# A change to a kernel

A Trainium2 kernel in Tile. Each change is traced through the code before it is run; then its result is given, and at the end why.

## The inputs

From the reference program:

~~~python
D_MODEL = 1024
BATCH = 1
SEQ = 512
DEPTH = 1
DEC_BATCH = 8
DEC_SEQ = 4
PAST_LEN = 4096
PAGE_SIZE = 128
MIX_WIDTH = D_MODEL
RET_WIDTH = MIX_WIDTH // 2
CONV_WIDTH = MIX_WIDTH - RET_WIDTH
RET_HEADS = 4
RET_DK = RET_WIDTH // RET_HEADS
RET_DV = RET_WIDTH // RET_HEADS
RET_CHUNK = 128
ROPE_BASE = 10000.0
CONV_K = 31
IN_WIDTH = 4 * RET_WIDTH + 2 * CONV_WIDTH
PEER_HEADS = 8
N_KEYS = 128
N_EXPERTS = N_KEYS * N_KEYS
PEER_DQ = 256
PEER_TOPK = 16
PEER_BLOCK = 128
ALPHA = (2.0 * DEPTH) ** 0.25
BETA = (8.0 * DEPTH) ** -0.25
LN_EPS = 1e-5
kernel_name = "hymba_retnet_conformer_peer_step"
_drawn_inputs = setup_inputs
def setup_inputs(seed: int = 0) -> dict:
    key = jax.random.key(seed)
    ks = jax.random.split(key, 24)
    def nrm(k, shape, scale):
        return jax.random.normal(k, shape, jnp.float32) * scale
    s_in = D_MODEL ** -0.5
    w_in = jnp.concatenate([
        nrm(ks[0], (DEPTH, D_MODEL, RET_WIDTH), s_in),
        nrm(ks[1], (DEPTH, D_MODEL, RET_WIDTH), s_in),
        nrm(ks[2], (DEPTH, D_MODEL, RET_WIDTH), s_in * BETA),
        nrm(ks[3], (DEPTH, D_MODEL, RET_WIDTH), s_in),
        nrm(ks[4], (DEPTH, D_MODEL, CONV_WIDTH), s_in),
        nrm(ks[5], (DEPTH, D_MODEL, CONV_WIDTH), s_in),
    ], axis=-1)
    return {
        "x_prompt": nrm(ks[6], (BATCH, SEQ, D_MODEL), 1.0),
        "x_sample": nrm(ks[7], (DEC_BATCH, DEC_SEQ, D_MODEL), 1.0),
        "state_retention": nrm(ks[8], (DEPTH, DEC_BATCH, RET_HEADS, RET_DK, RET_DV), 0.3),
        "cache_conv": nrm(ks[9], (DEPTH, DEC_BATCH, CONV_K - 1, CONV_WIDTH), 0.5),
        "w_in": w_in,
        "b_in": nrm(ks[10], (DEPTH, IN_WIDTH), 0.02),
        "dw_kernel": nrm(ks[11], (DEPTH, CONV_K, CONV_WIDTH), CONV_K ** -0.5),
        "dw_bias": nrm(ks[12], (DEPTH, CONV_WIDTH), 0.02),
        "conv_ln_g": 1.0 + nrm(ks[13], (DEPTH, CONV_WIDTH), 0.02),
        "conv_ln_b": nrm(ks[14], (DEPTH, CONV_WIDTH), 0.02),
        "w_out": nrm(ks[15], (DEPTH, MIX_WIDTH, D_MODEL), MIX_WIDTH ** -0.5 * BETA),
        "ln1_g": 1.0 + nrm(ks[16], (DEPTH, D_MODEL), 0.02),
        "ln1_b": nrm(ks[17], (DEPTH, D_MODEL), 0.02),
        "w_query": nrm(ks[18], (DEPTH, D_MODEL, PEER_HEADS * PEER_DQ), s_in),
        "sub_keys_1": nrm(ks[19], (DEPTH, PEER_HEADS, N_KEYS, PEER_DQ // 2), (PEER_DQ // 2) ** -0.5),
        "sub_keys_2": nrm(ks[20], (DEPTH, PEER_HEADS, N_KEYS, PEER_DQ // 2), (PEER_DQ // 2) ** -0.5),
        "peer_u": nrm(ks[21], (DEPTH, N_EXPERTS, D_MODEL), s_in),
        "peer_v": nrm(ks[22], (DEPTH, N_EXPERTS, D_MODEL), BETA * PEER_HEADS ** -0.5),
        "ln2_g": 1.0 + nrm(ks[23], (DEPTH, D_MODEL), 0.02),
        "ln2_b": nrm(jax.random.fold_in(key, 99), (DEPTH, D_MODEL), 0.02),
    }
def setup_inputs(seed=0):
    import zlib
    import numpy as np
    out = dict(_drawn_inputs(seed))
    spreads = {}
    factors = {'dw_bias': 4.716,
     'conv_ln_g': 18.189,
     'conv_ln_b': 35.664,
     'ln2_g': 23.428,
     'ln2_b': 23.394}
    for name, (base, spread) in spreads.items():
        noise = np.random.default_rng([zlib.crc32(name.encode()), seed]).standard_normal(out[name].shape)
        drawn = base * np.exp(spread * noise) if base else spread * noise
        out[name] = __import__('jax').numpy.asarray(drawn.astype(out[name].dtype))
    for name, factor in factors.items():
        out[name] = (out[name] * factor).astype(out[name].dtype)
    return out
~~~

## The kernel

This version passes the check below. Parts that the changes do not touch are left out, as marked.

~~~python
from contextlib import ExitStack
import numpy as np
import concourse.bass as bass
import concourse.tile as tile
from concourse import mybir
from concourse._compat import with_exitstack
F32 = mybir.dt.float32
F32R = mybir.dt.float32r
BF = mybir.dt.bfloat16
HF = mybir.dt.float16
I32 = mybir.dt.int32
U32 = mybir.dt.uint32
I16 = mybir.dt.int16
AF = mybir.ActivationFunctionType
OP = mybir.AluOpType
AX = mybir.AxisListType
PSUM = bass.MemoryType.PSUM
D = 1024
NP, NS = 512, 32
NT = NP + NS
SB, SQ = 8, 4
H, DH, C = 4, 128, 128
CW, CK = 512, 31
PH, NK, TK = 8, 128, 16
PAST = 4096
ALPHA = 2.0 ** 0.25
EPS = 1e-5
NR = NT - 128
NG2 = NS + 128
ND = NR - NG2
TB = 8
GS = 2.0 ** 13
KX = 48
K5 = 40
K4 = (56, 120)
UV = 4
FREE = 8
TB_AT = (31, 40, 56, 80)
SECOND = 34
TURN = (90, 92)
S_AT = 8
GATED = 116
EG = (32, 20, 44, 32)
E0S = (0, 32, 52, 96)
ROWS = [(a, TK // (a + 1)) for a in range(TK)]
NCAND = sum(n for _, n in ROWS)
def _consts():
    f = np.float32
    parts = {}
    pos = np.concatenate([np.arange(128), PAST + np.tile(np.arange(SQ), SB), np.arange(128, NP)]).astype(f)
    inv = (f(10000.0) ** (-np.arange(0, DH, 2, dtype=f) / f(DH))).astype(f)
    ang = (pos[None, :] * inv[:, None]).astype(f)
    cos, sin = np.cos(ang).astype(f), np.sin(ang).astype(f)
    parts["cos"] = np.concatenate([cos, cos], 0)
    parts["sin"] = np.concatenate([-sin, sin], 0)
    lg = np.log(1.0 - 2.0 ** (-5.0 - np.arange(H)))
    i = np.arange(C)
    mp = (i[:, None] <= i[None, :])[:, None, :] * (DH ** -0.5) * np.exp(-(i + 1.0)[:, None] * lg)[:, :, None]
    parts["mask_p"] = mp.reshape(128, -1)
    s = np.arange(NS)
    si, sb = s % SQ, s // SQ
    ms = ((sb[:, None] == sb[None, :]) & (si[:, None] <= si[None, :]))[:, None, :] * (DH ** -0.5)
    ms = ms * np.exp(-(si + 1.0)[:, None] * lg)[:, :, None]
    parts["mask_s"] = np.zeros((H, NS, H, NS))
    for h in range(H):
        parts["mask_s"][h, :, h] = ms[:, h]
    parts["mask_s"] = parts["mask_s"].reshape(128, -1)
    parts["kc_p"] = (DH ** -0.5) * np.exp((C - 1.0 - i)[:, None] * lg)
    parts["gq_p"] = np.exp((i + 1.0)[:, None] * lg)
    parts["gq2_p"] = np.exp(2 * (i + 1.0)[:, None] * lg)
    for n, v in (("kc_s", (DH ** -0.5) * np.exp((SQ - 1.0 - si)[:, None] * lg)),
                 ("gq_s", np.exp((si + 1.0)[:, None] * lg)), ("gq2_s", np.exp(2 * (si + 1.0)[:, None] * lg))):
        parts[n] = v.T.reshape(128, 1)
    parts["blk"] = np.tile((sb[:, None] == np.arange(SB)[None, :]) * 1.0, (H, 1))
    parts["ident"] = np.eye(128)
    parts["onesm"] = np.full((128, 128), 1.0 / CW)
    parts["eye32"] = np.tile(np.eye(32), (4, 1))
    late = ("ident",)
    off, arr = {}, []
    for part in (0, 1):
        names = [n for n in parts if (n in late) == bool(part)]
        cols = 0
        for n in names:
            off[n] = (part, cols, parts[n].shape[1])
            cols += parts[n].shape[1]
        arr.append(np.concatenate([parts[n].astype(f) for n in names], 1))
    return arr, off
(CONST, CONST2), COFF = _consts()
GAMMA = [1.0 - 2.0 ** (-5.0 - h) for h in range(H)]
@with_exitstack
def tile_step(ctx: ExitStack, tc: tile.TileContext, a, o):
    nc = tc.nc
    V, S, T, G = nc.vector, nc.scalar, nc.tensor, nc.gpsimd
    per = ctx.enter_context(tc.tile_pool(name="per", bufs=1))
    gp = ctx.enter_context(tc.tile_pool(name="gp", bufs=3))
    gw = ctx.enter_context(tc.tile_pool(name="gw", bufs=3))
    wps, right = ExitStack(), ExitStack()
    wp = wps.enter_context(tc.tile_pool(name="wp", bufs=4, side="right", reuse_waits="tile"))
    first = ExitStack()
    sel = [first.enter_context(tc.tile_pool(name="sel", bufs=2, side="right"))]
    scratch = [sel[0]]
    dr = ctx.enter_context(tc.tile_pool(name="dr", bufs=1, space=bass.MemoryType.DRAM))
    front = ExitStack()
    gx = front.enter_context(tc.tile_pool(name="gx", bufs=1, reuse_waits="tile"))
    fe = front.enter_context(tc.tile_pool(name="fe", bufs=1, reuse_waits="tile"))
    wk = front.enter_context(tc.tile_pool(name="wk", bufs=2, reuse_waits="tile"))
    ps = front.enter_context(tc.tile_pool(name="ps", bufs=5, space=PSUM, reuse_waits="tile"))
    ps0 = front.enter_context(tc.tile_pool(name="ps0", bufs=3, space=PSUM, reuse_waits="tile"))
# ... lines 109 to 111 left out
    def mmps():
        turn[0] += 1
        return banks[turn[0] % len(banks)].tile([128, 512], F32, name="mm")
    xt_v = a["xT"]
    lead2 = gp.tile([128, 2048], F32, name="g")
    xT0 = lead2[:, 0:8 * 160].rearrange("p (k t) -> p k t", k=8)
    cst = [fe.tile([128, CONST.shape[1]], F32, name="cst"), per.tile([128, CONST2.shape[1]], F32, name="cst2")]
    def cc(n):
        part, c, w = COFF[n]
        return cst[part][:, c:c + w]
    cols = per.tile([128, 24 + 12 + 4 * CK], F32, name="cols")
# ... lines 123 to 125 left out
    def load_w(view, c0, places=(), after=None):
        ws = []
        for q in range(2):
            w = wp.tile([128, 8, 256], F32, name="w") if not places or places[q] is None else places[q]
            load = nc.sync.dma_start(w, view[c0 // 256 + q])
            if after is not None:
                behind(load, after)
            ws.append(w)
        return ws
    def load_win(blk):
        return load_w(a["w_in"], blk * 512)
    blk = fe.tile([128, 8 * (NR - NS) + 8 * NR], F32, name="blk")
# ... lines 138 to 146 left out
    def bc_row(name, src, n, pool=per, q=nc.scalar, after=None):
        t = pool.tile([128, n], F32, name=name)
        load = q.dma_start(t, bass.AP(tensor=src.tensor, offset=src.offset, ap=[[0, 128], [1, n]]))
        if after is not None:
            (await_ if q is nc.gpsimd else behind)(load, after)
        return t
    ln = []
    def shared():
        return per.tile([128, 2 * D], F32, name="ln")
    def norm_rows(which, after=None):
        t = shared()
        ln[:] = [t[:, 0:D], t[:, D:]]
        for half, part in zip(ln, "gb"):
            src = a[f"{which}_{part}"]
            load = nc.gpsimd.dma_start(half, bass.AP(tensor=src.tensor, offset=src.offset, ap=[[0, 128], [1, D]]))
            if after is not None:
                await_(load, after)
    ident, onesm = cc("ident"), cc("onesm")
    def behind(ins, other):
        tc.add_manual_dep(ins.ins, other.ins.name, mybir.DependencyInfo(
            mybir.DependencyClass.NoSync, mybir.DependencyReason.DATA), reason="order")
    def await_(ins, other):
        tc.add_manual_dep(ins.ins, other.ins.name, mybir.DependencyInfo(
            mybir.DependencyClass.Sync, mybir.DependencyReason.DATA), reason="order")
    def small(name, shape, dt=F32, bufs=2):
        return wk.tile(shape, dt, name=name, bufs=bufs)
    iot = per.tile([128, NK, 2], HF, name="iot")
    flat = iot.rearrange("p k b -> p (k b)")
    V.memset(flat, 1.0)
    def keep_busy(k, bank, after=None):
        for _ in range(k):
            mm = T.matmul(bank[:, 0:256], flat[:, 0:128], flat, start=True, stop=True, skip_group_check=True)
            if after is not None:
                behind(mm, after)
    row = per.tile([128, NK], BF, name="row")
    G.iota(row, pattern=[[1, NK]], base=0, channel_multiplier=0, allow_small_or_imprecise_dtypes=True)
    unit_k = per.tile([128, 2], F32, name="unit_k")
    G.memset(unit_k[:, 0:1], 1.0)
    G.memset(unit_k[:, 1:2], float(NK))
    mhalf = per.tile([128, 1], F32, name="mhalf")
    G.memset(mhalf, -0.5)
    eps_c = per.tile([128, 1], F32, name="eps_c")
    G.memset(eps_c, EPS)
    def rsqrt(dst, var):
        G.tensor_scalar(dst, var, EPS, None, op0=OP.add)
        G.tensor_tensor(dst, dst, mhalf[:dst.shape[0]].to_broadcast(list(dst.shape)), op=OP.pow)
    def pick(name, shape, dt=F32, bufs=2):
        return sel[0].tile(shape, dt, name=name, bufs=bufs if len(sel) < 2 else 1)
    u_p = fe.tile([128, 4, CK + NP], F32, name="u_p")
    G.memset(u_p[:, :, 0:CK - 1], 0.0)
    G.memset(u_p[:, :, CK - 1 + NP:], 0.0)
    dwt = fe.tile([128, 4, 4, 8], F32, name="dwt")
# ... lines 199 to 203 left out
    u_s = fe.tile([128, 4, SB, CK - 1 + SQ], F32, name="u_s")
    Rst = fe.tile([128, H, DH], F32, name="Rst")
    def project(w, m, xT, c0, n):
        p = mmps()
        if "begun" not in steps:
            steps["begun"] = True
            keep_busy(24, p)
        for k in range(8):
            T.matmul(p[:, :n], w[m // 2][:, k, (m % 2) * 128:(m % 2 + 1) * 128], xT[:, k, c0:c0 + n],
                     start=(k == 0), stop=(k == 7))
        return p[:, :n]
    def rope(w, blk, xT, n, col0, outs):
        for h in range(H):
            p = project(w, h, xT, 0, n)
            b = b_col[:, blk * 4 + h:blk * 4 + h + 1]
            B = small("ropeB", [128, 416], bufs=1)[:, :n]
            for to, of in ((slice(0, 64), slice(64, 128)), (slice(64, 128), slice(0, 64))):
                ins = S.activation(B[to], p[of], AF.Identity, bias=b[of])
            for c0, c1, dst in outs:
                V.scalar_tensor_tensor(dst[:, h], p[:, c0:c1], b, cc("cos")[:, col0 + c0:col0 + c1], op0=OP.add,
# ... lines 224 to 228 left out
    def glu(wcg, wca, xT, n, p0, s0=None, ms=range(4)):
        first = None
        for m in ms:
            p = project(wcg, m, xT, 0, n)
            sg = small("sg", [128, 416], bufs=1)
            ins = S.activation(sg[:, :n], p, AF.Sigmoid, bias=b_col[:, 20 + m:21 + m])
            first = first or ins
            p = project(wca, m, xT, 0, n)
            bca = b_col[:, 16 + m:17 + m]
            L = n if s0 is None else s0
            V.scalar_tensor_tensor(u_p[:, m, CK - 1 + p0:CK - 1 + p0 + L], p[:, 0:L], bca, sg[:, 0:L],
                                   op0=OP.add, op1=OP.mult)
            if s0 is not None:
                c = slice(s0, s0 + NS)
                V.scalar_tensor_tensor(u_s[:, m, :, CK - 1:], p[:, c].rearrange("p (b i) -> p b i", b=SB), bca,
                                       sg[:, c].rearrange("p (b i) -> p b i", b=SB), op0=OP.add, op1=OP.mult)
        return first
    def silu_gate(w, xT, n, outs, table):
        for m in range(4):
            p = project(w, m, xT, 0, n)
            b = b_col[:, 12 + m:13 + m]
            if table:
                for c0, c1, dst in outs:
                    S.activation(dst[:, m], p[:, c0:c1], AF.Silu, bias=b)
                continue
            sg = small("sg", [128, 416], bufs=1)
            S.activation(sg[:, :n], p, AF.Sigmoid, bias=b)
            for c0, c1, dst in outs:
                V.scalar_tensor_tensor(dst[:, m], p[:, c0:c1], b, sg[:, c0:c1], op0=OP.add, op1=OP.mult)
    def conv(y, L, p0):
        for m in range(4):
            S.activation(y[:, m], u_p[:, m, p0:p0 + L], AF.Identity, bias=dwb[:, m:m + 1], scale=dw[:, m, 0:1])
            for k in range(1, CK):
                V.scalar_tensor_tensor(y[:, m], u_p[:, m, p0 + k:p0 + k + L], dw[:, m, k:k + 1], y[:, m],
                                       op0=OP.mult, op1=OP.add)
    def tap_rows(m, L, p0, place):
        w = L + CK - 3
        rows = place[:, 0:4 * w].rearrange("p (g t) -> p g t", g=4)
        for g in range(4):
            for j in range(4):
                S.activation(rows[j * 32:j * 32 + 32, g], u_p[g * 32:g * 32 + 32, m, p0 + j:p0 + j + w], AF.Copy)
        taps = small("taps", [128, 32, 32], bufs=1)
        V.tensor_tensor(taps, cc("eye32").unsqueeze(1).to_broadcast([128, 32, 32]),
                        dwt[:, m].rearrange("p g k -> p (g k)").unsqueeze(2).to_broadcast([128, 32, 32]), op=OP.mult)
        return rows, taps.rearrange("p (g k) c -> p g k c", g=4)
    def conv_taps(y, m, L, rows, taps):
        p = mmps()
        for k in range(8):
            for g in range(4):
                T.matmul(p[g * 32:g * 32 + 32, :L], taps[:, g, k], rows[:, g, 4 * k:4 * k + L], start=(k == 0),
                         stop=(k == 7))
            if k % 2:
                yield
        S.activation(y[:, m], p[:, :L], AF.Identity, bias=dwb[:, m:m + 1])
    def conv_s(y, after):
        yp = y.rearrange("p m (b i) -> p m b i", b=SB)
        for k in range(CK):
            w = dw[:, :, k].unsqueeze(2).unsqueeze(3).to_broadcast([128, 4, SB, SQ])
            if k == 0:
                behind(G.tensor_tensor(yp, u_s[:, :, :, 0:SQ], w, op=OP.mult), after)
                G.tensor_tensor(y, y, dwb.unsqueeze(2).to_broadcast([128, 4, NS]), op=OP.add)
                continue
            t = small("tap_s", [128, 4, SB, SQ], bufs=1)
            G.tensor_tensor(t, u_s[:, :, :, k:k + SQ], w, op=OP.mult)
            G.tensor_add(yp, yp, t)
    def conv_norm(y, n):
# ... lines 295 to 303 left out
        rs = small("ropeB", [128, 416], bufs=1)
        S.activation(rs[:, :n], pv[:, :n], AF.Sqrt, bias=eps_c)
        V.reciprocal(rs[:, :n], rs[:, :n])
        for m in range(4):
            last = V.tensor_mul(y[:, m, :n], y[:, m, :n], rs[:, :n])
            S.activation(y[:, m, :n], y[:, m, :n], AF.Silu, bias=cg_b[:, m:m + 1], scale=cg_g[:, m:m + 1])
        return last
    bv = [None]
    def project_v(w, xT, c0, v=None):
        p = mmps()
        for q in range(2):
            for k in range(8):
                T.matmul(p[:, q * 256:(q + 1) * 256], xT[:, k, c0:c0 + C], w[q][:, k, :], start=(k == 0), stop=(k == 7))
        if v is None:
            v = fe.tile([128, 512], F32, name="v", bufs=4)
        V.tensor_add(v, p, bv[0])
        return v
    def project_vs(w, xT, c0, after):
# ... lines 322 to 328 left out
        v = fe.tile([128, 512], F32, name="v", bufs=4)
# ... lines 330 to 333 left out
    def head_norm(po, kind, nh):
# ... lines 335 to 345 left out
        on = small("on", [128, 512])
        for h in range(nh):
            S.activation(on[:, h * DH:(h + 1) * DH], po[:, h * DH:(h + 1) * DH], AF.Identity, bias=nb[:, h:h + 1],
                         scale=rs[:, h:h + 1])
        return on
    def gate_heads(on, gT, c0):
        pt = mmps().rearrange("p (h t) -> p h t", h=H)
        for h in range(H):
            T.transpose(pt[:, h], on[:, h * DH:(h + 1) * DH], ident)
        V.tensor_mul(gT[:, :, c0:c0 + C], gT[:, :, c0:c0 + C], pt)
    def k_tokens(kT, c0):
        pt = mmps()
        kt = small("ktok", [128, 512], bufs=1)
        for h in range(H):
            T.transpose(pt[:, h * DH:(h + 1) * DH], kT[:, h, c0:c0 + C], ident)
        for h in range(H):
            S.activation(kt[:, h * DH:(h + 1) * DH], pt[:, h * DH:(h + 1) * DH], AF.Copy, scale=cc("kc_p")[:, h:h + 1])
        return kt
    def scores(qT, kT, c0):
        pa = mmps()
        for h in range(H):
            T.matmul(pa[:, h * 128:(h + 1) * 128], kT[:, h, c0:c0 + C], qT[:, h, c0:c0 + C], start=True, stop=True)
        sc = small("sc", [128, 512])
        V.tensor_mul(sc, pa, cc("mask_p"))
        return sc
    def attend(chunk, sc, qT, v, c0):
        po = mmps()
        for h in range(H):
            hs = slice(h * DH, (h + 1) * DH)
            T.matmul(po[:, hs], sc[:, h * 128:(h + 1) * 128], v[:, hs], start=True, stop=(chunk == 0))
            if chunk:
                T.matmul(po[:, hs], qT[:, h, c0:c0 + C], Rst[:, h], start=False, stop=True)
        return po
    def advance(chunk, kt, v):
# ... lines 380 to 383 left out
        if chunk == 0:
            S.activation(Rst.rearrange("p h d -> p (h d)"), pk, AF.Copy)
        else:
            for h in range(H):
                V.scalar_tensor_tensor(Rst[:, h], Rst[:, h], float(GAMMA[h] ** C), pk[:, h * DH:(h + 1) * DH],
# ... lines 389 to 391 left out
    def load_states(b, r0, q=nc.scalar):
        return q.dma_start(r0, a["state_retention"][0, b:b + 2].rearrange("b h d e -> d b h e"))
    def retain_s(qT, kT, v, gT):
        n = NS
        flat = lambda t: t.rearrange("p h t -> p (h t)")
        rows = [slice(h * n, (h + 1) * n) for h in range(H)]
        pa = mmps()
        for h in range(H):
            T.matmul(pa[rows[h], 0:n], kT[:, h], qT[:, h], start=True, stop=True)
        T.transpose(pa[:, 128:256], flat(kT), ident)
        kt = small("ktok", [128, 512], bufs=1)[:, 0:DH]
        S.activation(kt, pa[:, 128:256], AF.Copy, scale=cc("kc_s"))
        yield
        sc = small("sc", [128, 512])[:, 0:128]
# ... lines 406 to 411 left out
        for b, place in ((0, states), (6, states6), (2, room[:, 0:D]), (4, room[:, D:])):
# ... lines 413 to 416 left out
            for j in range(2):
                S.activation(vx[:, j * DH:(j + 1) * DH], v, AF.Copy, scale=cc("blk")[:, b + j:b + j + 1])
                cs = slice((b + j) * SQ, (b + j + 1) * SQ)
                S.activation(qm[:, j, :, cs], qT[:, :, cs], AF.Copy)
            if b in (2, 4):
                load_states(b, r0, nc.sync)
            for j in range(2):
                for h in range(H):
                    T.matmul(po[rows[h]], qm[:, j, h], r0[:, j, h], start=False, stop=(b == 4 and j == 1),
                             skip_group_check=True)
            yield
            for h0 in (0, 2):
                pks = [mmps()[:, 0:256] for _ in range(2)]
                for h, pk in zip((h0, h0 + 1), pks):
                    T.matmul(pk, kt[rows[h]], vx[rows[h]], start=True, stop=True)
                for h, pk in zip((h0, h0 + 1), pks):
                    V.scalar_tensor_tensor(r0[:, :, h], r0[:, :, h], float(GAMMA[h] ** SQ),
# ... lines 434 to 436 left out
        on = head_norm(po, "s", 1)
# ... lines 438 to 457 left out
    def layer_norm(t, n, g, b, src=None, table=False):
        st = gw.tile([128, 2, 6], F32, name="lst", bufs=3)
        mv = gw.tile([128, 2], F32, name="lmv", bufs=3)
        halves = [slice(q * 512, (q + 1) * 512) for q in range(2)]
        for q, c in enumerate(halves):
            V.bn_stats(st[:n, q], src[q][:n] if src else t[:n, c])
        V.bn_aggr(mv[:n], st[:n])
        rs = gw.tile([128, 1], F32, name="lrs", bufs=3)
        if table:
            S.activation(rs[:n], mv[:n, 1:2], AF.Sqrt, bias=eps_c[:n])
        else:
            rsqrt(rs[:n], mv[:n, 1:2])
# ... lines 470 to 477 left out
    def residual(bank, xT, blocks, c0):
        for j, k in enumerate(blocks):
            T.matmul(bank[:, j * 128:(j + 1) * 128], xT[:, k, c0:c0 + 128], scaled, start=(j == 0), stop=False,
                     skip_group_check=True)
# ... lines 482 to 496 left out
    def mix_s(x1, gT, y, wo):
        p = mmps()
        for src, k0 in ((y, 4), (gT, 0)):
            for k in range(4):
                for j in range(4):
                    T.matmul(p[j * NS:(j + 1) * NS, 0:256], src[:, k, 0:NS], wo[j][:, k0 + k, :],
                             start=(k0 == 4 and k == 0), stop=(k0 == 0 and k == 3))
        for j in range(4):
            c = slice(j * 256, (j + 1) * 256)
            V.scalar_tensor_tensor(x1[:NS, c], x1[:NS, c], ALPHA, p[j * NS:(j + 1) * NS, 0:256], op0=OP.mult, op1=OP.add)
    def mix_norm(x1, n, x1T, c0, src=None, after=None):
        layer_norm(x1, n, ln[0], ln[1], src)
        for q in range(2):
            bank = mmps()
            if "values" in steps:
                keep_busy(24, bank, steps.pop("values"))
            pt = bank.rearrange("p (k t) -> p k t", k=4)
            for k in range(4):
                mm = T.transpose(pt[:, k, :n], x1[:n, (q * 4 + k) * 128:(q * 4 + k + 1) * 128], ident[:n, :n])
                if after is not None:
                    behind(mm, after)
            S.activation(x1T[:, q * 4:q * 4 + 4, c0:c0 + n], pt[:, :, :n], AF.Copy)
    def keys_or_scratch():
        return scratch[0].tile([128, 2 * D], F32, name="keys", bufs=1)
    keys = []
    def load_keys(q=nc.scalar, after=None, pool=None):
        room = pool.tile([128, 2 * D], F32, name="keys") if pool else keys_or_scratch()
        keys[:] = [room.rearrange("p (h s k) -> p h s k", h=PH, s=2)]
        load = q.dma_start(keys[0], a["keysT"])
        if after is not None:
            await_(load, after)
    def top16(dst, idx, s, w):
        first = V.max(dst[:, 0:8], s)
        V.max_index(idx[:, 0:8], dst[:, 0:8], s)
        V.match_replace(s, dst[:, 0:8], s, -3.0e38)
        V.max(dst[:, 8:16], s)
        V.max_index(idx[:, 8:16], dst[:, 8:16], s)
        return first
    def key_scores(heads, sb, p0=0):
        p = mmps()
        w = heads[0][1](0).shape[1]
        for b, (h, q_of) in enumerate(heads):
            for s in range(2):
                T.matmul(p[p0 + b * w:p0 + (b + 1) * w, s * NK:(s + 1) * NK], q_of(s), keys[0][:, h, s], start=True,
                         stop=True)
        S.activation(sb.rearrange("p s k -> p (s k)"), p[p0:p0 + len(heads) * w, :2 * NK], AF.Copy)
    def retrieve(score_of, hs, n, E, gate, e0, later=None):
        nh = len(hs)
        vf = pick("vf", [128, 2, nh, 2, TK])
        vv, fi = vf[:, 0], vf[:, 1]
        iu = pick("iu", [128, nh, 2, TK], U32)
        for j, hh in enumerate(hs):
            sb = score_of(hh)
            for s in range(2):
                first = top16(vv[:n, j, s], iu[:n, j, s], sb[:n, s], NK)
                if later:
                    later(first)
        V.tensor_tensor(fi[:n], iu[:n], unit_k[:n].unsqueeze(1).unsqueeze(3).to_broadcast([n, nh, 2, TK]), op=OP.mult)
        cand = pick("cand", [128, 2, nh, NCAND], bufs=1)
# ... lines 556 to 567 left out
        if E is E0:
            V.tensor_copy(ci[:n], cand[:n, 1])
        else:
            S.activation(ci[:n], cand[:n, 1], AF.Copy)
        pf = pick("pf", [128, nh, TK, 2], BF)
        V.tensor_copy(pf[:n], pu[:n].unsqueeze(3).to_broadcast([n, nh, TK, 2]))
        for j in range(0, nh, 2):
            m = min(2, nh - j)
            oh = pick("oh", [128, 2, TK, NCAND], I16, bufs=1)[:n, :m]
            dims = [n, m * TK, NCAND // 2, 2]
            V.tensor_tensor(oh.rearrange("p h k (c b) -> p (h k) c b", b=2),
                            row[:n, 0:NCAND].rearrange("p (c b) -> p c b", b=2).unsqueeze(1).to_broadcast(dims),
                            pf[:n, j:j + m].rearrange("p h k b -> p (h k) b").unsqueeze(2).to_broadcast(dims),
                            op=OP.is_equal)
# ... lines 582 to 590 left out
        V.reciprocal(sm[:n], sm[:n])
        V.tensor_mul(gate[:n, e0:e0 + nh], ex[:n], sm[:n].unsqueeze(2).to_broadcast([n, nh, TK]))
    def fresh(q_of):
        def score_of(h):
            sb = pick("score", [128, 2, NK])
            key_scores([(h, lambda s: q_of(h, s))], sb)
            return sb
        return score_of
    gx2, fence, held, marks, dots, listed = [], [], {}, [], [], []
    def hold(k, ins):
        held[k] = ins
    def gather(x1, idx, gate, acc, slots):
        late = len(slots) == 128 and x1 is not x1_0
        for k in slots:
            if x1 is x1_0:
                pools = (gp, gp, gp, gx, per) if k < K5 else (gp, gp, gp, gx) if k < KX else (gp, gp, gp, per)
                if KX <= k < K4[0] or k >= K4[1]:
                    pools = (gp,)
            elif late:
                pools = (gp, gp, gp, per if k < FREE else gx2[0]) if k < 60 else (gp, gp, gp, gx2[0], bx)
            else:
                pools = (gp, gp, gp, per) if k < len(slots) - 4 else (gp,)
            pool = pools[k % len(pools)]
            t = shared() if pool is per else pool.tile([128, 2 * D], F32, name="g")
            at = step(k) if late and k >= FREE else -1
            while at >= len(marks):
                yield
            fetch = G.indirect_dma_start(out=t, out_offset=None, in_=a["uv"],
                                         in_offset=bass.IndirectOffsetOnAxis(ap=idx[:, k:k + 1], axis=0))
            if at >= 0:
                tc.add_manual_dep(fetch.ins, marks[at].ins.name, mybir.DependencyInfo(
                    mybir.DependencyClass.Sync, mybir.DependencyReason.DATA), reason="pace")
            act = gw.tile([128, 2], F32, name="act")
# ... lines 624 to 628 left out
            elif at >= 0:
                behind(dot, fence[0])
            if late and "rows" in steps:
                behind(dot, steps["rows"])
            dots.append(dot)
            wgt = gw.tile([128, 1], F32, name="wgt")
            gate_ = S.activation(act[:, 1:2], act[:, 0:1], AF.Gelu)
            if x1 is x1_0 and k >= GATED and "scores" in steps:
                behind(gate_, steps["scores"])
            S.activation(wgt, act[:, 1:2], AF.Copy, scale=gate[:, k:k + 1])
            v = t[:, D:]
            if k == slots[0]:
                S.activation(acc, v, AF.Copy, scale=wgt)
            else:
                V.scalar_tensor_tensor(acc, v, wgt, acc, op0=OP.mult, op1=OP.add)
            yield
    def finish(x1, f, n, dsts, t, table=False, q=nc.sync):
        for h in range(2):
            c = slice(h * 512, (h + 1) * 512)
            V.scalar_tensor_tensor(t[:n, c], x1[:n, c], ALPHA, f[h][:n], op0=OP.mult, op1=OP.add)
        layer_norm(t, n, ln[0], ln[1], table=table)
        for p0, p1, dst in dsts:
            q.dma_start(dst, t[p0:p1])
    def run(*gens):
        live = list(gens)
        while live:
            for g in list(live):
                for _ in range(g[1]):
                    if next(g[0], "end") == "end":
                        live.remove(g)
                        break
    x1_0 = per.tile([128, D], F32, name="x1_0")
    x1_dram = dr.tile([NG2, D], F32, name="x1_dram")
    E0 = per.tile([128, PH, TK], F32, name="E0")
    GT0 = per.tile([128, PH, TK], F32, name="GT0")
    I0 = per.tile([128, PH * TK], I32, name="I0")
    acc0 = per.tile([128, D], F32, name="acc")
    GSP = {"s": (32, 4), "b": (128, 1)}
    Eg, GTg, Ig = {}, {}, {}
    for g, (w_, r_) in GSP.items():
        Eg[g] = per.tile([128, PH // r_, TK], F32, name=f"E{g}")
        GTg[g] = per.tile([128, PH // r_, TK], F32, name=f"GT{g}")
        Ig[g] = per.tile([128, PH // r_ * TK], I32, name=f"I{g}")
    e1T = per.tile([128, ND], F32, name="e1T")
    e1H = per.tile([128, ND], HF, name="e1H")
    e2T = per.tile([128, ND], HF, name="e2T")
    gtT = per.tile([128, 2, ND], HF, name="gtT")
    n = NR
    lead = gp.tile([128, 4, 4, 128], F32, name="g")
# ... lines 678 to 681 left out
    samples = fe.tile([128, 4, 4, NS], F32, name="samples")
# ... lines 683 to 687 left out
    W0[2] = load_w(a["w_in"], 2 * 512, [t.rearrange("p (k e) -> p k e", k=8) for t in (
        gx.tile([128, 2 * D], F32, name="g"), per.tile([128, 8 * n], F32, name="x1T")[:, 0:2 * D])])
    gated = glu(W0[5], W0[4], xT0, 160, 0, 128)
    G.iota(iot, pattern=[[1, NK], [0, 2]], base=0, channel_multiplier=0, allow_small_or_imprecise_dtypes=True)
    bv[0] = bc_row("b_v", a["b_in"][:, 1024:1536], 512, fe, after=gated)
    for m in range(4):
# ... lines 694 to 704 left out
    on = head_norm(po, "p", H)
# ... lines 706 to 709 left out
    x1T0 = gp.tile([128, 8, 128], F32, name="g")
    xr = fe.tile([128, D], F32, name="xr0")
# ... lines 712 to 717 left out
    scaled = per.tile([128, 128], F32, name="scaled")
    S.activation(scaled, ident, AF.Copy, scale=ALPHA)
    mix_norm(x1_0, 128, x1T0, 0, [x1_0[:, 0:512], x1_0[:, 512:]])
    g0_gates = GT0.rearrange("p h k -> p (h k)")
    advance(0, k_tokens(k0, 0), v0)
    states = fe.tile([128, D], F32, name="states")
    states6 = fe.tile([128, D], F32, name="xr0")
    for b, place in ((0, states), (6, states6)):
        behind(load_states(b, place.rearrange("p (b h e) -> p b h e", b=2, h=H)), lastk)
    xT = per.tile([128, 8, n], F32, name="x1T")
# ... lines 728 to 731 left out
    for h0 in range(0, PH, 2):
        w = load_w(a["w_query"], h0 * 256)
        qq = small("qe", [128, 4, 128], bufs=1)
        for hs in ([h0], [h0 + 1]) if h0 == 0 else ([h0, h0 + 1],):
            for h in hs:
                for s in range(2):
                    m = (h - h0) * 2 + s
                    S.activation(qq[:, m], project(w, m, x1T0, 0, 128), AF.Copy)
            retrieve(fresh(lambda h, s: qq[:, (h - h0) * 2 + s]), hs, 128, E0, GT0, hs[0],
                     led and (lambda ins: behind(ins, led[0])))
            ss = slice(hs[0] * TK, (hs[-1] + 1) * TK)
            c = V.tensor_copy(I0[:, ss], E0.rearrange("p h k -> p (h k)")[:, ss])
            led = led or [c]
    conv_s(yS, normed)
    now = tc.cur_priority
# ... lines 747 to 750 left out
    tc.cur_priority = now
    first.close()
    qp = ExitStack()
    qs0 = qp.enter_context(tc.tile_pool(name="qp", bufs=1, side="right", reuse_waits="tile")).tile([128, 4, n], F32, name="qs")
    scratch[0] = right.enter_context(tc.tile_pool(name="kp", bufs=1, side="right", reuse_waits="tile"))
    def woven(large, small_):
        for _ in large:
            banks[:] = [ps0]
            next(small_, None)
            banks[:] = [ps]
        banks[:] = [ps0]
        for _ in small_:
            pass
    def later_conv(y, L, p0):
        room = [blk[:, j * 2048:(j + 1) * 2048] for j in range(2)]
        rows = {}
        for m in range(4):
            glu(W0[5], wca, xT, L, p0, ms=[m])
            yield
            if m == 1:
                rows[0] = tap_rows(0, L, p0, room[0])
            if m == 2:
                yield from conv_taps(y, 0, L, *rows[0])
        w = load_win(2)
        for m in range(1, 4):
            rows[m] = tap_rows(m, L, p0, room[m % 2])
            vs.append(project_v(w, xT, 128 * (m - 1)))
            yield
            yield from conv_taps(y, m, L, *rows[m])
    banks[:] = [ps]
    r = slice(NS, n)
# ... lines 782 to 791 left out
    def before(c):
        c0 = C * (c - 1)
        return scores(qT, kT, c0), k_tokens(kT, c0)
    def retain(c, sc, kt):
        c0 = C * (c - 1)
        po = attend(c, sc, qT, vs[c], c0)
        advance(c, kt, vs[c])
        ons[c] = head_norm(po, "p", H)
# ... lines 800 to 808 left out
    def mix_a(c0, place):
        xrs[c0] = place
        pms[c0], _ = mix_mm(gT, y, c0, wo, x1T)
    def mix_b(c0, m, after=None):
        mix_norm(xrs[c0], m, x1T, c0, pms[c0], after)
        if c0 < NG2:
            nc.sync.dma_start(x1_dram[c0:min(c0 + m, NG2)], xrs[c0][:min(m, NG2 - c0)])
    norm_rows("ln1")
    gate_heads(ons[1], gT, NS)
# ... lines 818 to 827 left out
    xrs[0], pms[0] = fe.tile([128, D], F32, name="xr0"), None
# ... lines 829 to 831 left out
    mix_a(NS + 2 * C, fe.tile([128, D], F32, name="states"))
# ... lines 833 to 836 left out
    def first_query(m, c0, c1):
        for k in range(8):
            last = T.matmul(pq0[m][:, c0:c1], wq[m // 2][:, k, (m % 2) * 128:(m % 2 + 1) * 128], x1T[:, k, c0:c1],
                            start=(k == 0), stop=(k == 7), skip_group_check=True)
        return last
# ... lines 842 to 851 left out
    uvp = ctx.enter_context(tc.tile_pool(name="uvp", bufs=UV, reuse_waits="tile"))
    gap = ctx.enter_context(tc.tile_pool(name="gap", bufs=1, reuse_waits="tile"))
    GW = {2: gap.tile([128, EG[2], ND], F32, name="Ga")}
    bx = ctx.enter_context(tc.tile_pool(name="bx", bufs=1, reuse_waits="tile"))
    bsel = ctx.enter_context(tc.tile_pool(name="bsel", bufs=1))
    left = ExitStack()
    rp = left.enter_context(tc.tile_pool(name="rp", bufs=1, reuse_waits="tile"))
    sel[0] = left.enter_context(tc.tile_pool(name="sel", bufs=2))
    rk = left.enter_context(tc.tile_pool(name="rk", bufs=1, reuse_waits="tile"))
    leftp = ExitStack()
    pq = leftp.enter_context(tc.tile_pool(name="pq", bufs=4, space=PSUM, reuse_waits="tile"))
    psp = [leftp.enter_context(tc.tile_pool(name="psp", bufs=4, space=PSUM, reuse_waits="tile"))]
    banks[:] = [pq]
    def places(e, ne):
        g = max(i for i in range(4) if E0S[i] <= e)
        return GW[g][:, e - E0S[g]:e - E0S[g] + ne]
    def place(e):
        return places(e, 1)[:, 0]
    def scores_of(e, ne=1):
        sp = psp[0].tile([128, 2, ND], F32, name="sp")
        for i in range(ne):
            u = uvp.tile([128, D], F32, name="uv").rearrange("p (k e) -> p k e", k=8)
            nc.sync.dma_start(u, a["ut"][e + i])
            for k in range(8):
                mm = T.matmul(sp[:, i], u[:, k], x1T[:, k, NG2:], start=(k == 0), stop=(k == 7), skip_group_check=True)
        return (sp[:, 0:ne] if ne > 1 else sp[:, 0]), mm
    eg = rp.tile([128, 4, PH, TK], F32, name="eg")
    sb = bx.tile([128, 2 * D], F32, name="g").rearrange("p (h s k) -> p h s k", h=PH, s=2)
    ss_ = bsel.tile([128, 2, 2, NK], F32, name="ss")
    qs = {}
    q_at = lambda c0, w: lambda h, s: qs[h // 2][:, h % 2 * 2 + s, c0:c0 + w]
    DG = ((0, 128), (128, ND - 128))
    qs1 = rk.tile([128, 4, n], F32, name="qs")
# ... lines 885 to 900 left out
    def early_keys(e0, e1):
        for e in range(e0, e1, 2):
            sp, mm = scores_of(e, 2)
            steps["scores"] = S.activation(places(e, 2), sp, AF.Gelu)
        return mm
    turned = [early_keys(*x) for x in ((E0S[2], TURN[0]), TURN)]
    for g, (c0, m) in enumerate(DG):
        ef = eg[:m, g].rearrange("p h k -> p (h k)")
        ei = rp.tile([128, 128], I32, name="ei")[:m]
        V.tensor_copy(ei, ef)
        V.tensor_scalar(ei, ei, NK - 1, None, op0=OP.bitwise_and)
        e1 = rp.tile([128, 128], F32, name="e1", bufs=2)[:m]
        V.tensor_copy(e1, ei)
        e2 = ef
        V.tensor_sub(e2, ef, e1)
        V.tensor_scalar(e2, e2, 1.0 / NK, None, op0=OP.mult)
        p = mmps().rearrange("p (q t) -> p q t", q=4)
        for q, t in enumerate((e1, e2, eg[:m, 2 + g].rearrange("p h k -> p (h k)"))):
            mm = T.transpose(p[:, q, :m], t, ident[:m, :m])
            if q == 0:
                behind(mm, turned[g])
        gr = rp.tile([128, 128], F32, name="gr", bufs=2)[:, :m]
        S.activation(gr, p[:, 2, :m], AF.Copy, scale=GS)
        cs = slice(c0, c0 + m)
        S.activation(e1T[:, cs], p[:, 0, :m], AF.Copy, scale=-1.0)
        S.activation(e1H[:, cs], p[:, 0, :m], AF.Copy)
        S.activation(e2T[:, cs], p[:, 1, :m], AF.Copy)
        for q in range(2):
            V.tensor_copy(gtT[:, q, cs], gr)
            if q < 1:
                V.tensor_sub(gr, gr, gtT[:, q, cs])
    def topk_of(g, score_of, h0, nh, n, later=None):
        retrieve(score_of, range(h0, h0 + nh), n, Eg[g], GTg[g], h0, later)
        ss = slice(h0 * TK, (h0 + nh) * TK)
        V.tensor_copy(Ig[g][:, ss], Eg[g].rearrange("p h k -> p (h k)")[:, ss])
    w_, r_ = GSP["s"]
    keys_done = early_keys(TURN[1], E0S[3])
    gbs = ExitStack()
    gb = gbs.enter_context(tc.tile_pool(name="gb", bufs=1, side="right", reuse_waits="tile"))
    GW[0] = gb.tile([128, EG[0], ND], F32, name="Gb")
    left.close()
    leftp.close()
    psp[:] = [ctx.enter_context(tc.tile_pool(name="psc", bufs=2, space=PSUM, reuse_waits="tile"))]
    pbs = ExitStack()
    pdn = [pbs.enter_context(tc.tile_pool(name="pbd", bufs=3, space=PSUM, reuse_waits="tile"))]
    sel[:] = [bsel, True]
    dw_ = ctx.enter_context(tc.tile_pool(name="dw_", bufs=3, reuse_waits="tile"))
    gc = ctx.enter_context(tc.tile_pool(name="gc", bufs=1, reuse_waits="tile"))
    GW[1] = gc.tile([128, EG[1], ND], F32, name="Gc")
    def pairs_of(x, t1):
        return x[:, t1:t1 + TB].rearrange("p (a b) -> p a b", b=2).unsqueeze(2)
    def build(bt, e0, ne, nt, ahead=False):
        def rows(t1):
            A = bt.tile([128, TB * NK], HF, name="A", bufs=2 if ahead else 3)
            if t1 // TB % 2:
                A = A.rearrange("p (a k b) -> p a k b", b=2, k=NK)
                V.tensor_tensor(A, iot.unsqueeze(1).to_broadcast([128, TB // 2, NK, 2]),
                                pairs_of(e1H, t1).to_broadcast([128, TB // 2, NK, 2]), op=OP.is_equal)
                A = [A[:, t // 2, :, t % 2] for t in range(TB)]
            else:
                A = A.rearrange("p (t k) -> p t k", t=TB)
                for t in range(TB):
                    S.activation(A[:, t], row, AF.Abs, bias=e1T[:, t1 + t:t1 + t + 1])
                S.activation(A, A, AF.Relu, bias=1.0, scale=-1.0)
                A = [A[:, t] for t in range(TB)]
            M = bt.tile([128, TB // 2, ne, 2], HF, name="M", bufs=1)
            V.tensor_tensor(M, iot[:, e0:e0 + ne].unsqueeze(1).to_broadcast([128, TB // 2, ne, 2]),
                            pairs_of(e2T, t1).to_broadcast([128, TB // 2, ne, 2]), op=OP.is_equal)
            B = bt.tile([128, 2, TB // 2, ne, 2], HF, name="B")
            for q in range(2):
                made = V.tensor_tensor(B[:, q], M, pairs_of(gtT[:, q], t1).to_broadcast([128, TB // 2, ne, 2]), op=OP.mult)
            if ahead and t1 < nt:
                steps["rows"] = made
            return A, B
        unit, gate, ready = max(nt, TB), [], []
        for u in range(0, ND, unit):
            while len(ready) * TB < u + unit:
                ready.append(rows(len(ready) * TB))
            if ahead and u == 0:
                gate.append((yield))
            for t in range(u, u + unit):
                if t % nt == 0:
                    bank = pdn[0].tile([128, nt, ne if ahead else 128], F32, name="mm")
                    pt = bank[:, :, :ne]
                    if t == 0 and not ahead:
                        keep_busy(24, bank.rearrange("p t e -> p (t e)"), keys_done)
                A, B = ready[t // TB]
                for q in range(2):
                    mm = T.matmul(pt[:, t % nt], A[t % TB], B[:, q, t % TB // 2, :, t % 2], start=(q == 0),
                                  stop=(q == 1))
                    if t == q == 0 and gate:
                        behind(mm, gate[0])
                if t % nt == nt - 1:
                    while ahead and len(ready) * TB < min(ND, u + 2 * unit):
                        ready.append(rows(len(ready) * TB))
                    yield pt, slice(t - nt + 1, t + 1), mm
    def s_stage(e, n=ND):
        (sp, mm), G_ = scores_of(e), place(e)
        W = dw_.tile([128, ND], F32, name="W")
        S.activation(W[:, :n], sp[:, :n], AF.Gelu)
        if n < ND:
            S.activation(G_[:, n:], sp[:, n:], AF.Gelu)
        V.tensor_mul(G_[:, :n], G_[:, :n], W[:, :n])
        return mm
    def first_keys():
        with tc.tile_pool(name="bt", bufs=2, reuse_waits="tile") as bt:
            done, units = 0, ND // TB
            for pt, ts, mm in build(bt, 0, E0S[3], TB):
                part = lambda e0, e1: pt[:, :, e0:e1].rearrange("p t e -> p e t")
                to = lambda e0, e1: places(e0, e1 - e0)[:, :, ts]
                cuts = sorted({0, done, EG[0], E0S[2], E0S[3]})
                for e0, e1 in zip(cuts, cuts[1:]):
                    if e0 < done or e0 >= E0S[2]:
                        last = V.scalar_tensor_tensor(to(e0, e1), part(e0, e1), 1.0 / GS, to(e0, e1), op0=OP.mult,
                                                      op1=OP.mult)
                    else:
                        S.activation(to(e0, e1), part(e0, e1), AF.Copy, scale=1.0 / GS)
                while done < E0S[2] * (ts.stop // TB) // units:
                    s_stage(done, ts.stop)
                    done += 1
                if ts.stop == S_AT:
                    topk_of("s", lambda h: ss_[:, h], 0, PH // r_, 128, lambda ins, last=last: behind(ins, last))
        return last
    def last_keys():
        with tc.tile_pool(name="bt", bufs=2, reuse_waits="tile") as bt:
            b = build(bt, E0S[3], EG[3], 16, True)
            next(b)
            got = b.send((yield))
            while got:
                pt, ts, _ = got
                S.activation(GW[3][:, :, ts], pt.rearrange("p t e -> p e t"), AF.Copy, scale=1.0 / GS)
                yield
                got = next(b, None)
    def v_row(e):
        vt = uvp.tile([128, D], F32, name="uv")
        nc.sync.dma_start(vt, a["uv"][e * NK:(e + 1) * NK, D:])
        return vt
    def v_products(e, vt, b, qs=(0, 1)):
        W = place(e)
        return [T.matmul(pB[b][q], W[:, b * 128:(b + 1) * 128], vt[:, q * 512:(q + 1) * 512], start=False,
                         stop=(e == NK - 1), skip_group_check=True) for q in qs]
    def v_stage(e):
        vt = v_row(e)
        for b in range(2):
            mm = v_products(e, vt, b)[-1]
        marks.append(mm)
    def phases():
        b = last_keys()
# ... lines 1049 to 1054 left out
        gd = ctx.enter_context(tc.tile_pool(name="gd", bufs=1, side="right", reuse_waits="tile"))
        GW[3] = gd.tile([128, EG[3], ND], F32, name="Gd")
        more = iter(range(E0S[3], NK))
        for e in range(E0S[1], E0S[3]):
            v_stage(e)
            if SECOND <= e < SECOND + ND // 8:
                if (e - SECOND) % 2 == 0:
                    b.send(marks[-1] if e == SECOND else None)
            elif e >= SECOND:
                marks.append(s_stage(next(more)))
            yield
        for _ in b:
            pass
        for e in more:
            marks.append(s_stage(e))
        for e in range(E0S[3], NK - UV):
            v_stage(e)
            yield
        ends = [(e, v_row(e)) for e in range(NK - UV, NK)]
        last = None
        for b, qs in ((0, (0, 1)), (1, (0,)), (1, (1,))):
            for e, vt in ends:
                ps_ = v_products(e, vt, b, qs)
                if last is not None:
                    for p in ps_:
                        behind(p, last)
                if e % 2 and not (b and e < NK - 1):
                    marks.append(ps_[-1])
                yield
            last = ps_[-1]
    def step(k):
        return k * 19 // 16
    def lists_b(i):
        if i not in listed:
            last = dots[-1]
            listed.append(i)
            topk_of("b", lambda h: sb[:, h], i * 2, 2, 128, lambda ins: behind(ins, last))
    def fetched():
        def room():
            return gp.tile([128, 2 * D], F32, name="g")[:, :D]
# ... lines 1095 to 1097 left out
        x1s = per.tile([128, D], F32, name="x1_0")
        for b in range(r_):
            nc.scalar.dma_start(x1s[b * w_:(b + 1) * w_], x1_dram[0:w_])
        ac = per.tile([128, D], F32, name="acc")
        for k, _ in enumerate(gather(x1s, Ig["s"], GTg["s"].rearrange("p h k -> p (h k)"), ac, range(PH // r_ * TK))):
            if k in TB_AT:
                lists_b(TB_AT.index(k))
            yield
        norm_rows("ln2")
# ... lines 1107 to 1112 left out
        x1b = per.tile([128, D], F32, name="x1_0")
        nc.scalar.dma_start(x1b, x1_dram[NS:NG2])
        ac = per.tile([128, D], F32, name="acc")
        for k, _ in enumerate(gather(x1b, Ig["b"], GTg["b"].rearrange("p h k -> p (h k)"), ac, range(128))):
            if len(dots) - 128 in TB_AT:
                lists_b(TB_AT.index(len(dots) - 128))
            if len(dots) - 128 == 60:
                norm_rows("ln2")
            yield
        finish(x1b, [ac[:, 0:512], ac[:, 512:]], 128, [(0, 128, o[0][0, 128:256])], room(), True, nc.scalar)
        yield
    for _ in gather0:
        pass
    fence.append(first_keys())
    pbs.close()
    pdn[0] = ctx.enter_context(tc.tile_pool(name="pdn", bufs=2, space=PSUM, reuse_waits="tile"))
    pacc = ctx.enter_context(tc.tile_pool(name="pacc", bufs=1, space=PSUM, reuse_waits="tile"))
    pB = [[pacc.tile([128, 512], F32, name=f"pB{b}{q}") for q in range(2)] for b in range(2)]
# ... lines 1131 to 1133 left out
    gx2.append(ctx.enter_context(tc.tile_pool(name="gx2", bufs=1, reuse_waits="tile")))
    run((phases(), 1), (fetched(), 1))
    for b in range(2):
        t = gp.tile([128, 2 * D], F32, name="g")[:, :D]
# ... lines 1138 to 1141 left out
_OUTS = [((1, 512, 1024), 'float32'), ((8, 4, 1024), 'float32'), ((1, 1, 4, 128, 128), 'float32'),
         ((1, 1, 30, 512), 'float32'), ((1, 8, 4, 128, 128), 'float32'), ((1, 8, 30, 512), 'float32')]
def layouts(inputs):
# ... lines 1145 to 1152 left out
    arr = {
# ... lines 1154 to 1157 left out
        "cache_conv": i["cache_conv"], "cacheT": i["cache_conv"][0].transpose(2, 0, 1),
        "ut": i["peer_u"][0].reshape(NK, NK, 8, 128).transpose(1, 3, 2, 0),
        "uv": np.concatenate([i["peer_u"][0], i["peer_v"][0]], 1).reshape(NK, NK, 2 * D).transpose(1, 0, 2).reshape(NK * NK, -1),
    }
    return {k: np.ascontiguousarray(v) for k, v in arr.items()}
def kernel(**inputs):
# ... lines 1164 to 1167 left out
    for name, v in layouts(inputs).items():
        arrays[f"in_{name}_dram"] = v
        args[name] = nc.dram_tensor(f"in_{name}_dram", v.shape, mybir.dt.from_np(v.dtype), kind="ExternalInput").ap()
    outs = []
    for n, (shape, dtype) in enumerate(_OUTS):
        dt = mybir.dt.from_np(np.dtype(dtype))
        outs.append(nc.dram_tensor(f"out_{n}_dram", shape, dt, kind="ExternalOutput").ap())
    with tile.TileContext(nc, schedule_with_timeline_sim=True) as tc:
        tile_step(tc, args, outs)
    r = _run(nc, [arrays], core_ids=[0])
    return tuple(r.results[0][f"out_{n}_dram"] for n in range(len(_OUTS)))
~~~

## The check

Each version is built for the chip and then run in the instruction-level simulator with its race detector on. The run must end, and the outputs must be finite and agree with the reference within bounds. A version can fail by a data race, a semaphore race, a deadlock, NaN or inf, wrong values, a read of memory that it has not written, or a refusal by the build. The simulator fills memory that was never written with NaN and refuses most reads of bytes that still belong to an earlier tile. Tile gives a tile its slot at its first write; tiles of one tag take their slots in the order in which the code first writes them, while other ready work may be reordered; a deadlock over slots is found when the kernel is built. The race detector takes semaphore waits and drains, with what follows from them, as order. Queue order serves between TensorE's matmuls and transposes, except in the row-tile case below; on another engine it does not order a compute instruction's write after an earlier compute instruction's read, whatever the distance. It also counts as data races, when nothing orders them, two engines on one PSUM bank and 32-partition quadrant, reads included; two matmuls from different row tiles of one tiling mode into one bank and quadrant; and two Pool instructions in which different Q7 cores both read or both write the same 16 partitions, the cores being counted from each operand's start partition. A wait on an engine's compute instruction covers its earlier compute instructions. Most reads of SBUF or PSUM bytes last written under another tensor's name are refused, padding included.

## Change 1, to the kernel above

~~~diff
--- before.py
+++ after.py
@@ -35,7 +35,7 @@
 K4 = (56, 120)
 UV = 4
 FREE = 8
-TB_AT = (31, 40, 56, 80)
+TB_AT = (31, 40, 80, 100)
 SECOND = 34
 TURN = (90, 92)
 S_AT = 8
@@ -951,7 +951,10 @@
         return x[:, t1:t1 + TB].rearrange("p (a b) -> p a b", b=2).unsqueeze(2)
     def build(bt, e0, ne, nt, ahead=False):
         def rows(t1):
-            A = bt.tile([128, TB * NK], HF, name="A", bufs=2 if ahead else 3)
+            if ahead and t1 // TB % 3 == 2:
+                A = bsel.tile([128, TB * NK], HF, name="ss")
+            else:
+                A = bt.tile([128, TB * NK], HF, name="A", bufs=2 if ahead else 3)
             if t1 // TB % 2:
                 A = A.rearrange("p (a k b) -> p a k b", b=2, k=NK)
                 V.tensor_tensor(A, iot.unsqueeze(1).to_broadcast([128, TB // 2, NK, 2]),
@@ -974,7 +977,7 @@
             return A, B
         unit, gate, ready = max(nt, TB), [], []
         for u in range(0, ND, unit):
-            while len(ready) * TB < u + unit:
+            while len(ready) * TB < min(ND, u + unit + (TB if ahead else 0)):
                 ready.append(rows(len(ready) * TB))
             if ahead and u == 0:
                 gate.append((yield))
@@ -991,7 +994,7 @@
                     if t == q == 0 and gate:
                         behind(mm, gate[0])
                 if t % nt == nt - 1:
-                    while ahead and len(ready) * TB < min(ND, u + 2 * unit):
+                    while ahead and len(ready) * TB < min(ND, u + 2 * unit + TB):
                         ready.append(rows(len(ready) * TB))
                     yield pt, slice(t - nt + 1, t + 1), mm
     def s_stage(e, n=ND):
~~~

### Trace

1. The hunks in order.
 - `TB_AT` goes from (31, 40, 56, 80) to (31, 40, 80, 100). It sets when `lists_b(2)` and `lists_b(3)` read `sb` and write `Eg`, `GTg` and `Ig` of group "b".
 - In `rows`, with `ahead`, every third `A` (blocks 2, 5, 8, ...) comes from `bsel`, tag "ss", instead of `bt`, tag "A".
 - The first fill in `build` reaches `u + unit + TB` when `ahead`, which is 3 blocks instead of 2.
 - The refill bound grows by `TB`, so one extra block stays outstanding.

2. Slot "ss". `ss_` is [128,2,2,128] F32, 2048 bytes per partition; the new `A` is 8*128 HF, also 2048 bytes. Could `A` take bytes still in use? The last printed use of `ss_` is `topk_of("s", lambda h: ss_[:, h], ...)` inside `first_keys`, which is traced before `phases` starts. Block 2 is even, so its first writer is `S.activation(A[:, t], row, AF.Abs, ...)`, which waits for the release of `ss_`. Nothing behind that release needs block 2.

3. The extra block. ND = 416-160 = 256, hence 32 blocks; nt = unit = 16. First fill: 0, 8 and 16 are below 24, so blocks 0, 1, 2. The refill at u=0 goes up to 40, adding blocks 3 and 4; at u=16 it adds 5 and 6; at the end the bound is capped at 256.
 - `A`: blocks 0 and 1 hold `bt`, 2 holds "ss". Blocks 3 and 4 follow 0 and 1; 5 follows 2; 6 follows 3. Every predecessor's matmuls are already traced.
 - `B`: the tag has the pool's 2 slots, so B of block 2 waits for the matmuls of block 0, which are traced later. Is that a cycle? Those matmuls need only A0, B0, a bank and the gate, a `v_stage(34)` product. `steps["rows"]` is set only for t1 < 16, that is blocks 0 and 1. The matmuls can be placed first, so no cycle shows here.

4. Do the later lists come before their first use? Heads 2i and 2i+1 fill `Ig["b"]` columns 32i to 32i+31. Taking 128 dots from `gather0` (its creation is not printed; K4 and GATED fit 128) and 32 from "s" (PH//4*16), `len(dots) - 128` is 33+k after slot k of "b". List 1 runs after k=7, list 2 after k=47 (before column 64), list 3 after k=67 (before column 96). The indices are written in time. Pacing yields repeat a value but skip none, and `listed` guards repeats.

5. What else does list 3 hold open? It reads `sb[:, h]`, and `top16` also writes it through `match_replace`. `sb` is `bx.tile([128, 2 * D], F32, name="g")`, with `bx` at bufs=1. In `gather`, from k=60 the pools are `(gp, gp, gp, gx2[0], bx)`. 60%5=0, 63 takes `gx2`, and 64%5=4 takes `bx.tile(..., name="g")`: the same single slot as `sb`. With the old constants list 3 came at 80, k=47, before any `bx` fetch. Now it comes at k=67, after the fetch of slot 64 has been traced.

6. Could the scheduler simply run list 3 ahead of fetch 64? Fetch 64 is the first write of its tile, so it waits for the release of `sb`, hence for list 3's `V.max`. `lists_b` takes `last = dots[-1]`, the dot of slot 67, and passes `behind(ins, last)`; `later(first)` in `retrieve` applies it to each first `V.max`. List 3 therefore has to follow dot 67.

7. Does dot 67 need slot 64? Its data does not: slots 65, 66 and 67 are `gp` tiles. Its `act`, though, is of tag "act" with 3 slots. The dot's own lines are left out, but `act[:, 0:1]` feeds the Gelu directly after `dots.append(dot)`, so the dot produces it. Tiles of one tag are first written in code order, so act 67 follows act 64, and act 67 takes act 64's slot, freed only after slot 64's Gelu and Copy. Dot 64 reads the tile that fetch 64 brings.

8. The loop closes: fetch 64 → release of `sb` → list 3 → dot 67 → act 64 → dot 64 → fetch 64. No reordering breaks it, because each link is a data, slot or explicit order edge. A shift of a few dots in `gather0` would not help while list 3 still falls after slot 64.

9. Ranking: the enlarged `rows` pipeline and "ss" hold up on the printed lines. The moved `TB_AT` entry makes a circular wait over the `bx` slot, on every schedule, and it is met while the kernel is built, before any value is computed. The forecast is a deadlock.

Verdict before the run: it deadlocks (chance of passing: 4 in 100).

### Result

The version deadlocked.

~~~text
DeadlockException: Deadlock detected!
Tile g_10317 (needed by I-10320, InstDMACopy from kernel.py::618) is waiting for a slot of tag 'g' (without tag= or offset=, a tile's tag is its name) of pool 'bx' (bufs=1); all of that tag's slots are held by g_3253.
Tile g_10474 (needed by I-10477, InstDMACopy from kernel.py::618) is waiting for a slot of tag 'g' (without tag= or offset=, a tile's tag is its name) of pool 'gp' (bufs=3); all of that tag's slots are held by g_10333, g_10349, g_10365.
Tile g_10522 (needed by I-10525, InstDMACopy from kernel.py::618) is waiting for a slot of tag 'g' (without tag= or offset=, a tile's tag is its name) of pool 'gx2' (bufs=1); all of that tag's slots are held by g_10442.
If the tiles on a line above must be live at the same time, raise bufs= for their tag or give some of them another tag.
  line 1178, in kernel: with tile.TileContext(nc, schedule_with_timeline_sim=True) as tc:
~~~

## Trying a fix

Steps 5 to 8 hold. The message's first line is their `bx` slot: g_3253, held, is `sb`, and g_10317 is fetch 64. The `gp` and `gx2` lines are later fetches queued behind it. The entry 100 sets it off; list 3 must precede slot 64.

~~~diff
--- before.py
+++ after.py
@@ -36,5 +36,5 @@
 UV = 4
 FREE = 8
-TB_AT = (31, 40, 80, 100)
+TB_AT = (31, 40, 80, 92)
 SECOND = 34
 TURN = (90, 92)
~~~

At 92, list 3 follows slot 59, behind dot 59 and five slots before `bx` is taken again, so the circle is gone. It still precedes column 96, and lists 2 and 3 stay later than before the change. The message names no waiting `A` or `B` tile, which speaks for the deeper `rows` pipeline. What remains is a race that the deadlock hid, perhaps around slot "ss" of `bsel`, or a different dot count in left-out lines. Chance of passing: 86 in 100.

The patched version passed the check.

The run confirms that the `bx` loop is gone, and that the "ss" slot and the third block in `rows` pass in the simulator, though not each alone; the patched version was not run on a chip. The patch cures the fault. It gives up eight slots of list 3's delay, from slot 67 to 59. The try's reading of the `gp` and `gx2` lines as later fetches queued behind it is likely, since the message names only slots.

## Why change 1 failed

The rule comes from the message and the code: a slot passes on only after the last use of its old tile, read or write, and that use must not wait for the new tile. In the first kernel the last `TB_AT` entry, 80, put list 3 after slot 47, before the first `bx` fetch, and that protected these lines.

On a chip. The build stops while the instructions are being ordered, so no program exists and nothing reaches a chip.

The trace in hindsight. The forecast was right. Steps 5 to 8 decided it, and they hold.

The counts agree: 128 + 32 + 68 dots make 228, and 228 - 128 = 100 at slot 67. Step 4 took 128 dots from `gather0`, whose creation is left out. Step 7's dot line is also left out, so the `act` link stays likely.

The deadlock stopped the build before steps 2 and 3 could be tested. The patched version keeps those hunks unchanged and passes, so the "ss" use and the extra block hold under the check.

To carry over. When a change moves the point at which a tile is last used, as the `TB_AT` entries do, find the first later tile that takes the same slot, whatever the pool's bufs. Check that the moved use does not wait, through data, a slot or an order edge, for work that needs the new tile.
